# A change to a kernel

A Trainium2 kernel in raw Bass. Each change is traced through the code before it is run; then its result is given, and at the end why.

## The inputs

From the reference program:

~~~python
D_MODEL = 1024
BATCH = 1
SEQ = 256
DEPTH = 1
GRID_W = 64
CTX_LEN = 256
A_HEADS = 8
A_HEAD_DIM = 64
D_A = A_HEADS * A_HEAD_DIM
LORA_W = 64
LORA_A = 64
LORA_G = 128
B_HEADS = 8
B_HEAD_DIM = 64
D_B = B_HEADS * B_HEAD_DIM
WIN_H = 8
WIN_W = 16
N_EXPERTS = 16
N_GROUPS = 4
EXPERTS_PER_GROUP = N_EXPERTS // N_GROUPS
TOP_K = 2
D_EXPERT = 512
RMS_EPS = 1e-6
GN_EPS = 64e-5
IN_SPLITS = (D_A, D_A, D_A, 2 * LORA_W, 2 * LORA_A, LORA_G, D_B, D_B, D_B, D_MODEL, D_MODEL)
IN_COLS = sum(IN_SPLITS)
IN_OFFSETS = tuple(int(o) for o in np.cumsum(IN_SPLITS)[:-1])
DEPTH_2 = 2
HEAD_DIM = 64
Q_BLOCK = 128
MIX_W = 256
N_BRANCH = 4
SB_HEADS = 4
NSA_HEADS = 4
NSA_GATES = 3
CMP_LEN = 32
CMP_STRIDE = 16
SEL_LEN = 64
SEL_TOPK = 16
WINDOW = 512
RET_HEADS = 4
RET_CHUNK = 128
GLA_HEADS = 4
GLA_DK = 32
GLA_DV = 64
GLA_LOWRANK = 16
GLA_TAU = 16.0
GLA_CHUNK = 64
PEER_HEADS = 8
N_KEYS = 128
N_EXPERTS_2 = N_KEYS * N_KEYS
PEER_TOPK = 16
PEER_QDIM = 256
PEER_BLOCK = 128
LN_EPS = 1e-5
def setup_inputs(seed=0):
    out = dict(first_inputs(seed))
    for name, value in second_inputs(seed + 1).items():
        if name != "x":
            out[name + "_2"] = value
    return out
def setup_inputs(seed=0):
    import zlib
    import numpy as np
    out = dict(_drawn_inputs(seed))
    spreads = {}
    factors = {'rw_w_lora_b': 4.612,
     'rw_k_a': 3.291,
     'rw_ln_g': 3.457,
     'rw_ln_b': 5.805,
     'na_q_g': 6.798,
     'na_k_g': 8.0,
     'na_rpb': 3.301,
     'nsa_cmp_pos_2': 5.32,
     'ret_gn_g_2': 26.851,
     'ret_gn_b_2': 25.591,
     'gla_w_alpha_2': 4.84,
     'gla_b_alpha_2': 8.0,
     'gla_norm_g_2': 24.931,
     'nsa_cmp_wk_2': 3.187}
    for name, (base, spread) in spreads.items():
        noise = np.random.default_rng([zlib.crc32(name.encode()), seed]).standard_normal(out[name].shape)
        drawn = base * np.exp(spread * noise) if base else spread * noise
        out[name] = jnp.asarray(drawn.astype(out[name].dtype))
    for name, factor in factors.items():
        out[name] = (out[name] * factor).astype(out[name].dtype)
    return out
~~~

## The kernel

This version passes the check below. Parts that the changes do not touch are left out, as marked.

~~~python
from contextlib import ExitStack
import numpy as np
import concourse.bass as bass
from concourse import mybir
F32 = mybir.dt.float32
F32R = mybir.dt.float32r
U32 = mybir.dt.uint32
I32 = mybir.dt.int32
ALU = mybir.AluOpType
ACT = mybir.ActivationFunctionType
AX = mybir.AxisListType.X
P = 128
D = 1024
# ... lines 14 to 21 left out
NH = 8
HD = 64
PAIRS = NH // 2
CH = 64
# ... lines 26 to 50 left out
class Core:
    def __init__(self, nc, ctx):
        self.nc, self.ctx = nc, ctx
        self.bank = [ctx.enter_context(nc.psum_tensor(f"bank{i}", [P, 512], F32)) for i in range(8)]
        self.ring = ctx.enter_context(nc.sbuf_tensor("ring", [P, RING, TILE], F32))
    def keep(self, name, shape, dt=F32):
        return self.ctx.enter_context(self.nc.sbuf_tensor(name, shape, dt))
# ... lines 58 to 87 left out
    S = Stage(nc, name)
# ... lines 89 to 97 left out
        ins = pe.matmul(out, lhsT, rhs, start=(n == 0), stop=(n == len(terms) - 1))
    return ins
def keep_busy(pe, C, out, n):
    for _ in range(n):
# ... lines 102 to 114 left out
    S = Stage(C.nc, name)
# ... lines 116 to 125 left out
def linear(C, name, tiles, jobs, kt=KT, extra=None, pairs=(), ahead=(), lead=None, loaded=0, ring=RING, beside=None):
    nc = C.nc
    S = Stage(nc, name)
# ... lines 129 to 132 left out
    last = {job[0]: j + 1 for j, job in enumerate(jobs)}
# ... lines 134 to 143 left out
        _, _, cols, turned, _, _, n, _, _, _ = jobs[j]
        return C.bank[j % NB][0:cols if turned else n, 0:n if turned else cols]
    with ExitStack() as local:
        w2 = local.enter_context(nc.sbuf_tensor(name + "_halves", [P, 2, 2, TILE], F32R)) if any(halves) else None
        with nc.Block() as block:
            @block.sync
            def _(sp):
                for n, src in enumerate(tiles):
# ... lines 152 to 154 left out
                    if old >= 0:
                        if halves[old]:
                            S.wait(sp, "low", nth[old] + 1)
                        if plain[old]:
                            S.wait(sp, "product", last[old])
# ... lines 160 to 166 left out
            def _(pe):
                at = -1
                keep_busy(pe, C, C.bank[NB - 1][:, :], 3)
                S.wait(pe, "acts_low", len(pairs))
                for j, (tile, c0, cols, turned, acts, t0, n, _, _, _) in enumerate(jobs):
                    if tile != at:
                        at = tile
# ... lines 174 to 194 left out
            def _(act):
                def high(i):
                    n = split_at[i]
                    arrived(act, n)
                    if i >= 2:
                        act.wait_ge(S["product"], last[split_at[i - 2]])
# ... lines 201 to 250 left out
def opening(C, A, consts, mod, M, g1, gc, xT, xc, xn, square):
    nc = C.nc
    S = Stage(nc, "opening")
    early = 4
    ones = C.sq["ones"]
    both = lambda a, k: a[:, k % 4, :]
    with ExitStack() as local:
        row = local.enter_context(nc.sbuf_tensor("mod_rows", [2, MOD_FIRST * 256], F32))
        rstd = local.enter_context(nc.sbuf_tensor("x_rstd", [P, ALL], F32))
        with nc.Block() as block:
# ... lines 261 to 328 left out
            def _(dve):
# ... lines 330 to 338 left out
                S.link(dve, dve.tensor_tensor(mod[:, 0:n, :], C.bank[4][:, 0:2 * n].rearrange("p (m c) -> p m c", c=2),
                                              M["bias"][:, 0:n].unsqueeze(2).broadcast_to([P, n, 2]), ALU.add), "mod")
# ... lines 341 to 344 left out
ROWS1, ROWS2 = 3 * NH, 2 * NH
def head_scales(C, A, Z, W, Q, weights):
    nc = C.nc
    S = Stage(nc, "heads")
    bank = C.bank
    kk = W["kk"]
    with ExitStack() as local:
# ... lines 352 to 357 left out
        with nc.Block() as block:
# ... lines 359 to 364 left out
            def _(pe):
# ... lines 366 to 377 left out
                for n in range(10):
                    if n >= 6:
                        pe.wait_ge(S["taken"], n - 5)
                    pe.wait_ge(S["inverse1" if n < 6 else "inverse2"], 1)
                    for q in range(2):
                        b = 2 * n + q
                        rows, to = (root1[:, :], back[:, b, :]) if n < 6 else (root2[:, :], back[:, b - 12, :])
                        ins = pe.matmul(bank[2 + n % 6][:, q * SEQ:(q + 1) * SEQ], to, rows, start=True, stop=True)
                    ins.then_inc(S["back"], 1)
            @block.scalar
            def _(act):
                for n in range(10):
                    if n < 2:
                        src = wide(Z["q"], n)
                    elif n < 6:
# ... lines 393 to 404 left out
            def _(dve):
# ... lines 406 to 419 left out
                for n in range(10):
# ... lines 421 to 428 left out
                    elif n < 6:
# ... lines 430 to 435 left out
                    ins.then_inc(S["taken"], 1)
        S.close()
SIDES = ("fwd", "bwd")
def delta(C, Z, W, B):
    nc = C.nc
    STEPS = 4
    stages = [Stage(nc, f"delta{n}") for n in range(STEPS)]
    UN = 2 * NH
    SQ = 5
    CC = 2
    bank = C.bank
    def tile(n, d):
        return (1, 0, 3, 2)[n] if d else n
    def tok(n, d):
        return slice(P * tile(n, d), P * tile(n, d) + P)
    def lat(n, d):
        return slice(P * tile(n, d) - CTX, P * tile(n, d) - CTX + P)
    def half(i):
        return slice(CH * i, CH * i + CH)
    def cols(h):
        return slice(HD * h, HD * h + HD)
    def units(a, d):
        return a[:, d * NH:(d + 1) * NH]
    qr, bb, kn, btok, ktok = B["qr"], B["bb"], B["kn"], B["btok"], B["ktok"]
    ein, eneg, tmp = B["ein"], B["eneg"], B["tmp"]
    X, MP, RQ, NT, FT, HB, ZT, SH = B["X"], B["MP"], B["RQ"], B["NT"], B["FT"], B["HB"], B["ZT"], B["SH"]
    V, yT = Z["v"], W["y"]
    groups = [(d, p) for d in range(2) for p in range(PAIRS)]
    NG = len(groups)
    quads = ((0, 0), (1, 1), (0, 1), (1, 0))
    def unit(d, p, i, c):
# ... lines 467 to 473 stand in the diff
    now = lambda n, i: (2 * n + i) % 3
    chunk = lambda i, d: i if d == 0 else 1 - i
    with nc.Block() as block:
        @block.tensor
        def _(pe):
            def project(n):
                S = stages[n]
                for d in range(2):
                    r = half(d)
                    if n:
                        pe.wait_ge(stages[n - 1]["masked"], 2)
                    product(pe, bank[6 + d][:, :], [(Z["lw"][r, tok(n, d)], W["wb"][r, :]),
                                                    (C.sq["ones"][r, :], W["w0"][r, :])]).then_inc(S["wl"], 1)
            def rates(n):
                S = stages[n]
                for d in range(2):
                    r = half(d)
                    if n:
                        pe.wait_ge(stages[n - 1]["masked"], 4)
                    for p in range(PAIRS):
                        ins = product(pe, rate_bank(n, d)[:, p * P:(p + 1) * P],
                                      [(W["ab"][r, p * P:(p + 1) * P], Z["la"][r, tok(n, d)])])
                    ins.then_inc(S["al"], 1)
            def logs(n):
                S = stages[n]
                for d, side in enumerate(SIDES):
                    pe.wait_ge(S["sig"], d + 1)
                    if n:
                        pe.wait_ge(stages[n - 1]["tok"], 6)
# ... lines 503 to 509 left out
            for step in range(STEPS):
                S = stages[step]
                latent = step >= 2
                last = step + 1 == STEPS
                for d in range(2):
                    pe.wait_ge(S["operands"], d + 1)
                    if step and d:
                        if latent and step > 2:
                            pe.wait_ge(stages[step - 1]["y"], 2)
                        else:
                            pe.wait_ge(stages[step - 1]["hb"], 4)
                    for q in range(2):
                        if d:
                            pe.wait_ge(S["x"], 2 * q + 2)
                        elif step and q:
                            pe.wait_ge(stages[step - 1]["state"], 4)
                        elif step > 2:
                            pe.wait_ge(stages[step - 1]["y_own_out"], 8)
                        for p in range(2 * q, 2 * q + 2):
                            for n, src in enumerate((bb, kn)):
                                for i, c in quads:
                                    at = (p % 2) * 256 + n * 128
                                    out = xbank(d, q, i ^ c)[half(c), at:at + 128]
                                    query = qr[half(i), d, p, :].rearrange("p (a c t) -> p a c t", a=2, c=CC)[:, :, c, :]
# ... lines 534 to 543 left out
                if not last:
                    project(step + 1)
                def products():
                    for d in range(2):
                        if not last:
                            pe.wait_ge(stages[step + 1]["sig"], d + 1)
                        for p in range(PAIRS):
                            for i, c in quads:
                                u = unit(d, p, i, c)
                                ins = pe.matmul(bank[6 + d][half(c), cols(u % NH)], X[half(c), u, 2, :],
                                                V[half(c), tile(step, d), cols(2 * p + i)], start=True, stop=True)
                        ins.then_inc(S["w"], 1)
                def turn_tokens():
                    for n, (d, what) in enumerate(turns):
                        pe.wait_ge(S["tails"], 2 * d + 2)
                        if n >= 4:
                            pe.wait_ge(S["tok"], n - 3)
                        elif n >= 2:
                            pe.wait_ge(S["w_out"], n - 1)
                        elif not last:
                            pe.wait_ge(stages[step + 1]["a"], n + 1)
                        for p in range(PAIRS):
# ... lines 566 to 603 stand in the diff
                        products()
                        turn_tokens()
                    elif s == 1 and not last:
                        logs(step + 1)
                for b in range(4):
# ... lines 609 to 618 stand in the diff
                for d in range(2):
                    for p in range(PAIRS):
                        for i, c in quads:
                            at = (d * PAIRS + p) * CH
                            ins = pe.matmul(bank[6 + (i ^ c)][half(i), at:at + CH], NT[half(c), unit(d, p, i, c), 0:CH],
                                            btok[half(c), d, cols(2 * p + i)], start=True, stop=True)
                ins.then_inc(S["factor"], 1)
                if not last:
                    pe.wait_ge(stages[step + 1]["decays"], 4)
                for d in range(2):
                    for p in range(PAIRS):
                        for i, c in quads:
                            h, at = 2 * p + i, (d * PAIRS + p) * CH
                            out = bank[4 + (i ^ c)][half(i), at:at + CH]
# ... lines 633 to 637 left out
                def advance(i):
                    for d in range(2):
                        if i:
                            pe.wait_ge(S["state"], d + 1)
                        elif step:
                            pe.wait_ge(stages[step - 1]["state"], 3 + d)
# ... lines 644 to 653 left out
                if latent:
                    for d in range(2):
                        for p in range(PAIRS):
                            for i, c in quads:
                                at = (d * PAIRS + p) * CH
                                ins = pe.matmul(bank[2 + (i ^ c)][half(i), at:at + CH], NT[half(c), unit(d, p, i, c), 0:CH],
                                                X[half(c), unit(d, p, i, c), 1, :], start=True, stop=True)
                    ins.then_inc(S["z"], 1)
                advance(1)
                if latent:
                    for d in range(2):
                        for p in range(PAIRS):
                            for i, c in quads:
                                u, at = unit(d, p, i, c), (d * PAIRS + p) * CH
                                out = bank[6 + (i ^ c)][half(i), at:at + CH]
                                pe.matmul(out, V[half(c), tile(step, d), cols(2 * p + i)], X[half(c), u, 3, :], start=True,
                                          stop=False, skip_group_check=True)
                                ins = pe.matmul(out, NT[half(c), u, CH:2 * CH], X[half(c), u, 1, :], start=False, stop=True,
# ... lines 672 to 675 left out
                    for d in range(2):
                        pe.wait_ge(S["state"], d + 1)
                        for p in range(PAIRS):
                            for c in range(CC):
                                for i in range(2):
                                    ins = pe.matmul(bank[4 + d][half(i), p * P + c * CH:p * P + c * CH + CH],
                                                    SH[half(i), now(step, chunk(c, d)), d, p, :], ZT[half(i), d, p, half(c)],
# ... lines 683 to 685 left out
        def _(pool):
            for step in (2, 3):
                S = stages[step]
                pool.wait_ge(S["operands"], 2)
                if step > 2:
                    pool.wait_ge(stages[step - 1]["y_state"], 2)
                pool.tensor_copy(ZT[:, :, :, :], qr[:, :, :, P:2 * P]).then_inc(S["queries"], 1)
        @block.scalar
        def _(act):
            def sigmoids(n):
                S = stages[n]
# ... lines 697 to 699 left out
            def gains(n):
                S = stages[n]
                for d in range(2):
                    act.wait_ge(S["al"], d + 1)
                    if n:
                        act.wait_ge(stages[n - 1]["operands"], d + 1)
# ... lines 706 to 709 left out
            def decays(n):
                S = stages[n]
                for d in range(2):
                    act.wait_ge(S["logs"], d + 1)
                    if n:
                        act.wait_ge(stages[n - 1]["whole"], 4)
                    for dst, scale in ((ein, 1.0), (eneg, -1.0)):
                        act.activation(dst[:, d, :, :].rearrange("p a c -> p (a c)"), bank[4 + d][:, :], ACT.Exp,
                                       scale=scale).then_inc(S["decays"], 1)
            sigmoids(0)
            gains(0)
            decays(0)
            for step in range(STEPS):
                S = stages[step]
                latent = step >= 2
                last = step + 1 == STEPS
# ... lines 726 to 738 stand in the diff
                        if not last:
                            gains(step + 1)
                        for n, (d, what) in enumerate(turns):
                            act.wait_ge(S["turned"], n + 1)
                            src = tbank(n)[:, :]
                            if what == "q":
                                for j in range(2):
                                    to = units(RQ, d)[:, :, 0:CH].rearrange("p (a j) t -> p a j t", j=2)[:, :, j, :]
                                    of = src.rearrange("p (a i c) -> p a i c", a=PAIRS, i=2)
                                    act.activation(to[half(0)], of[half(0), :, j, :], ACT.Copy)
                                    ins = act.activation(to[half(1)], of[half(1), :, 1 - j, :], ACT.Copy)
                            else:
                                ins = act.activation((btok if what == "b" else ktok)[:, d, :], src, ACT.Copy)
                            ins.then_inc(S["tok"], 1)
# ... lines 753 to 759 left out
                if latent:
                    act.wait_ge(S["y_own"], 1)
                    for i, c in quads:
                        for d in range(2):
                            at = lat(step, d).start + CH * c
                            act.activation(yT[half(i), d, :, at:at + CH],
# ... lines 766 to 768 left out
        def _(dve):
            def blend(n, d):
                S = stages[n]
                a = W["a"][:, d, :, :]
                dve.wait_ge(S["a"], d + 1)
                if n:
                    dve.wait_ge(stages[n - 1]["turned"], 3 * d + 1)
# ... lines 776 to 779 left out
                dve.tensor_tensor(kn[:, d, :, :], tmp[:, d, :, :], Z["k"][:, :, tok(n, d)], ALU.mult)\
                   .then_inc(S["kdir"], 1)
                dve.tensor_tensor(bb[:, d, :, :], a, W["kk"][:, :, tok(n, d)], ALU.mult).then_inc(S["kka"], 1)
            def operands(n, d):
                S = stages[n]
                parts = lambda a: a.rearrange("p a (c t) -> p a c t", c=CC)
                query, key, grown = parts(qr[:, d, :, 0:P]), parts(W["kk"][:, :, tok(n, d)]), parts(ein[:, d, :, :])
                edge, inner, outer = ((slice(0, 1), slice(1, CH), slice(0, CH - 1)) if d == 0 else
                                      (slice(CH - 1, CH), slice(0, CH - 1), slice(1, CH)))
                dve.wait_ge(S["decays"], 2 * d + 2)
                if n:
                    dve.wait_ge(stages[n - 1]["turned"], 6)
# ... lines 792 to 794 left out
                if n >= 2:
                    if n > 2:
                        dve.wait_ge(stages[n - 1]["queries"], 1)
# ... lines 798 to 807 left out
            dve.memset(SH[:, 0, :, :, :], 0.0).then_inc(stages[0]["zero"], 1)
# ... lines 809 to 812 left out
            for step in range(STEPS):
                S = stages[step]
                latent = step >= 2
                last = step + 1 == STEPS
                def whole(d):
                    return ein[:, d, :, CH - 1 if d == 0 else 0:P:CH]
                def tails(d):
                    decay = whole(d).unsqueeze(3).broadcast_to([P, PAIRS, CC, CH])
                    parts = lambda a: a[:, d, :, :].rearrange("p a (c t) -> p a c t", c=CC)
# ... lines 822 to 824 left out
                for d in range(2):
                    for q in range(2):
                        dve.wait_ge(S["pairs"], 2 * d + q + 1)
                        for j in range(2):
                            u = d * NH + 4 * q + j
                            dve.tensor_tensor(X[:, u:u + 3:2, :, :].rearrange("p u (n a) t -> p u n a t", n=2)[:, :, :, 0:w, :],
                                              xbank(d, q, j)[:, :].rearrange("p (u n a t) -> p u n a t", u=2, n=2, a=2)
                                              [:, :, :, 0:w, :],
                                              C.masks[:, 2 * d:2 * d + w, :].unsqueeze(1).unsqueeze(1)
                                              .broadcast_to([P, 2, 2, w, CH]), ALU.mult).then_inc(S["x"], 1)
                    for j in range(2):
                        dve.tensor_tensor(units(MP, d)[:, j::2, 0, :],
                                          mbank(d, j)[:, 0:256].rearrange("p (a t) -> p a t", a=PAIRS),
                                          C.masks[:, 2 * (1 - d), :].unsqueeze(1).broadcast_to([P, PAIRS, CH]), ALU.mult)\
# ... lines 839 to 846 stand in the diff
                    dve.wait_ge(S["w"], d + 1)
                    dve.tensor_copy(units(RQ, d)[:, :, CH:2 * CH], bank[6 + d][:, :].rearrange("p (h t) -> p h t", h=NH))\
                       .then_inc(S["w_out"], 1)
                for d in range(2):
                    for c in range(CC):
                        dve.tensor_tensor(FT[:, c, d, :, :], C.masks[:, 4, :].unsqueeze(1).broadcast_to([P, PAIRS, CH]),
                                          whole(d)[:, :, c:c + 1].broadcast_to([P, PAIRS, CH]), ALU.mult)\
                           .then_inc(S["whole"], 1)
                if not last:
                    for d in range(2):
# ... lines 857 to 873 stand in the diff
                dve.wait_ge(S["whole"], 4)
                for i, c in quads:
                    f = FT[half(i), c, :, :, :].rearrange("p d a t -> p (d a t)")
                    dve.tensor_tensor(f, f, bank[6 + (i ^ c)][half(i), :], ALU.add).then_inc(S["ft"], 1)
                def state(i):
                    for d in range(2):
# ... lines 880 to 885 left out
                if latent:
                    dve.wait_ge(S["z"], 1)
                    dve.wait_ge(S["queries"], 1)
                    for i, c in quads:
                        dve.tensor_tensor(ZT[half(i), :, :, half(c)], ZT[half(i), :, :, half(c)],
# ... lines 891 to 902 left out
    nc.clear_and_free_semaphores([sem for S in stages for sem in S.sems.values()])
    nc.all_engine_barrier()
def head_norm(C, name, src, dst, eps, gain, shift, centred, nt=PAIRS, cols=SEQ):
    nc = C.nc
    S = Stage(nc, name)
    half = nt * cols // 512
    with ExitStack() as local:
# ... lines 910 to 913 left out
        with nc.Block() as block:
# ... lines 915 to 925 left out
            def _(act):
                for i in range(half):
                    c = slice(i * 512, (i + 1) * 512)
# ... lines 929 to 936 left out
            def _(dve):
                if centred:
                    for i in range(half):
                        c = slice(i * 512, (i + 1) * 512)
# ... lines 941 to 945 left out
                for i in range(half):
                    c = slice(i * 512, (i + 1) * 512)
# ... lines 948 to 959 left out
def close(C, A, Z, y, ya, yb, gates, xT, mod, g2, h2, router):
    nc = C.nc
    S = Stage(nc, "close")
    bank = C.bank
# ... lines 964 to 969 left out
    with ExitStack() as local:
        sb = lambda name, shape, dt=F32: local.enter_context(nc.sbuf_tensor(name, shape, dt))
        gb = sb("g_lora", [P, NH * HD])
        pick, back, root = sb("y_pick", [P, 12, ROWS1]), sb("y_back", [NH, PAIRS, P]), sb("y_root", [NH, SEQ])
# ... lines 974 to 979 left out
        with nc.Block() as block:
            @block.sync
            def _(sp):
                for dst, src in ((gb[:, :], A["rw_g_lora_b"]), (pick[:, :, :], A["head_pick"]),
                                 (back[:, :, :], A["head_back"][0:NH, 0:PAIRS, :])):
# ... lines 985 to 987 left out
                for n in range(4):
                    if n >= 2:
                        sp.wait_ge(S["pair"], 2 * (n - 1))
                    sp.dma_start(out_tile(n), A["w_out"][n]).then_inc(S[f"out{n}"], 16)
# ... lines 992 to 995 left out
            def _(pe):
                for p in range(PAIRS):
                    for t in range(TT):
                        ins = pe.transpose(bank[p // 2][:, (p % 2) * SEQ + t * P:(p % 2) * SEQ + (t + 1) * P],
                                           Z["v"][:, TT + t, p * P:(p + 1) * P], C.sq["ident"])
                ins.then_inc(S["v_turned"], 1)
                for n in range(2):
                    pe.wait_ge(S["ya"], n + 1)
# ... lines 1004 to 1060 left out
            def _(act):
# ... lines 1062 to 1071 left out
                for n in range(2):
                    act.wait_ge(S["centred"], n + 1)
                    act.activation(sq[:, n, :], two(ya, 2 * n), ACT.Square).then_inc(S["squares"], 1)
# ... lines 1075 to 1098 left out
            def _(dve):
# ... lines 1100 to 1112 left out
                for n in range(2):
                    a = slice(2 * n, 2 * n + 2)
                    dve.tensor_tensor(ya[:, a, :], y[:, 0, a, :], y[:, 1, a, :], ALU.add).then_inc(S["ya"], 1)
# ... lines 1116 to 1118 left out
                for n in range(2):
                    dve.wait_ge(S["sum"], n + 1)
                    dve.wait_ge(S["ya"], n + 1)
# ... lines 1122 to 1183 left out
def na_attention(C, A, Z, Q, qn, kn, yb):
    nc = C.nc
    S = Stage(nc, "na")
    units = [(h, t) for h in range(NH) for t in range(TT)]
# ... lines 1188 to 1290 left out
def moe(C, A, h2, rw, rb, xT, mod):
    nc = C.nc
    S = Stage(nc, "moe")
# ... lines 1294 to 1314 left out
    with ExitStack() as local:
# ... lines 1316 to 1327 left out
        at = sb("r_at", [P, TT])
# ... lines 1329 to 1338 left out
        tok = sb("h2_tokens", [P, TT, 2, D], F32R)
# ... lines 1340 to 1350 left out
        with nc.Block() as block:
# ... lines 1352 to 1384 left out
            def _(pe):
# ... lines 1386 to 1435 left out
                pe.wait_ge(S["summed"], TT)
# ... lines 1437 to 1570 left out
            def _(dve):
# ... lines 1572 to 1639 left out
                for i in range(4):
                    c = slice((i % 2) * 512, (i % 2) * 512 + 512)
                    dve.wait_ge(S["tok_high"], i + 1)
                    dve.tensor_tensor(tok[:, i // 2, 1, c], sums(i // 2, i % 2)[:, :],
                                      tok[:, i // 2, 0, c].bitcast(F32), ALU.subtract).then_inc(S["tok_low"], 1)
# ... lines 1645 to 1655 left out
                for t in range(TT):
                    dve.tensor_reduce(four[:, t, :], sel[:, t, :].rearrange("p (g e) -> p e g", g=4), AX, ALU.add)\
                       .then_inc(S["summed"], 1)
# ... lines 1659 to 1707 left out
def first_block(C, A, xT, consts):
    nc = C.nc
    with ExitStack() as outer:
# ... lines 1711 to 1722 left out
        ya, yb = yab[:, 0:PAIRS, :], yab[:, PAIRS:2 * PAIRS, :]
        with ExitStack() as mid:
            sm = lambda name, shape: mid.enter_context(nc.sbuf_tensor(name, shape, F32))
            Z = {"r": sm("z_r", [P, PAIRS, SEQ]), "k": sm("z_k", [P, PAIRS, ALL]),
                 "v": sm("z_v", [P, 4, NH * HD]), "lw": sm("z_lw", [P, ALL]), "la": sm("z_la", [P, ALL]),
                 "lg": sm("z_lg", [P, SEQ]), "q": sm("z_q", [P, PAIRS, SEQ]), "kb": sm("z_kb", [P, PAIRS, ALL]),
                 "vb": sm("z_vb", [P, 4, NH * HD])}
            Q = {"pick": sm("head_pick", [P, 12, ROWS1]), "back": sm("head_back", [P, 12, P])}
            with ExitStack() as local:
# ... lines 1732 to 1739 left out
                sides = ((slice(0, CTX), gc, 1), (slice(CTX, ALL), g1, 0))
# ... lines 1741 to 1804 left out
            with ExitStack() as local:
                sl = lambda name, shape: local.enter_context(nc.sbuf_tensor(name, shape, F32))
                W = {"kk": C.ring[:, 5, :].rearrange("p (a c) -> p a c", a=PAIRS),
                     "a": sl("w_a", [P, 2, PAIRS, P]), "sig": sl("w_sig", [P, 2, NH * HD]),
                     "y": Z["vb"][:, :, :].rearrange("p a (b c) -> p (a b) c", c=SEQ)
                                          .rearrange("p (d a) c -> p d a c", d=2),
                     "wb": sl("lora_w", [P, NH * HD]), "ab": sl("lora_a", [P, NH * HD]),
                     "w0": sl("w0", [P, NH * HD])}
# ... lines 1813 to 1816 left out
                na_attention(C, A, Z, Q, Z["q"], Z["kb"], yb)
                with ExitStack() as inner:
                    si = lambda name, shape: inner.enter_context(nc.sbuf_tensor(name, shape, F32))
                    in_kb = lambda n: Z["kb"][:, n:n + 2, :].rearrange("p a c -> p (a c)")
                    in_ring = lambda n, m: C.ring[:, n:n + m, :].rearrange("p a c -> p (a c)")
                    B = {"qr": si("b_qr", [P, 2, PAIRS, 2 * P]), "btok": si("b_btok", [P, 2, NH * HD]),
# ... lines 1823 to 1829 stand in the diff
                         "NT": in_ring(3, 1).rearrange("p (u t) -> p u t", t=2 * CH),
                         "FT": in_ring(4, 1)[:, 0:8 * P].rearrange("p (c d a t) -> p c d a t", d=2, c=2, a=PAIRS),
                         "HB": in_ring(4, 1)[:, 8 * P:16 * P].rearrange("p (c n) -> p c n", c=2),
                         "bb": in_kb(0).rearrange("p (d a c) -> p d a c", d=2, a=PAIRS),
                         "kn": in_kb(2).rearrange("p (d a c) -> p d a c", d=2, a=PAIRS)}
                    delta(C, Z, W, B)
            close(C, A, Z, W["y"], ya, yb, gates, xT, mod, g2, h2,
# ... lines 1837 to 1842 left out
TOPK = 16
# ... lines 1844 to 1851 left out
def mixers(C, A, l_, v2, V, xT, mg, o, spare):
    nc = C.nc
    S = Stage(nc, "mix")
# ... lines 1855 to 1859 left out
    units = [(t, h) for t in range(TT) for h in range(H4)]
    N = len(units)
    NC = N_CMP
    NCH = SEQ // CH
    dk = 32
    bank = C.bank
    branch = [o[:, 2 * i:2 * i + 2, :] for i in range(4)]
    flat = lambda a: a[:, :, :].rearrange("p a t -> p (a t)")
    rows = lambda h: slice(HD * (h % 2), HD * (h % 2) + HD)
    half = lambda i: slice(CH * i, CH * i + CH)
    with ExitStack() as local:
# ... lines 1871 to 1894 left out
        last = sb("gla_last", [P, NCH])
# ... lines 1896 to 1924 left out
        def weave(step, lanes):
            for at, lane in lanes:
                for _ in range(at.count(step)):
                    next(lane)
        with nc.Block() as block:
# ... lines 1930 to 2155 left out
            def _(act):
# ... lines 2157 to 2263 left out
                def exp(n):
                    act.wait_ge(S["max"], n + 1)
                    for b in range(2):
                        part = sc[:, n % 2, b * SEQ:(b + 1) * SEQ]
# ... lines 2268 to 2304 left out
            def _(dve):
# ... lines 2306 to 2456 left out
                def normalise(n):
# ... lines 2458 to 2461 left out
                    for b in range(2):
                        part = sc[:, n % 2, b * SEQ:(b + 1) * SEQ]
                        dve.tensor_scalar(part, part, rs[:, n, b:b + 1], None, ALU.mult).then_inc(S["probs"], 1)
# ... lines 2465 to 2493 left out
def merge_peer(C, A, l_, V, x1, mg, o, zh, spare):
    nc = C.nc
    S = Stage(nc, "peer")
    NB = 4
    PAIR = KT // 2
    bank = C.bank
# ... lines 2500 to 2506 left out
    groups = []
# ... lines 2508 to 2523 left out
    with ExitStack() as local:
# ... lines 2525 to 2546 left out
        part = sb("peer_part", [P, 2, TOPK], U32)
# ... lines 2548 to 2564 left out
        use = [place[:j + 1].count(place[j]) for j in range(ROWS)]
# ... lines 2566 to 2574 left out
        with nc.Block() as block:
# ... lines 2576 to 2743 left out
            def _(act):
# ... lines 2745 to 2785 left out
                def totals(t):
                    for c in range(2):
                        act.wait_ge(S["combined"], 2 * t + c + 1)
                        part = y[:, t, c * 512:(c + 1) * 512]
                        act.activation(part, part, ACT.Copy, accum_out=total[:, t, c:c + 1]).then_inc(S["total"], 1)
# ... lines 2791 to 2803 left out
                act.activation(alpha[:, :], C.sq["ident"], ACT.Copy, scale=DN_ALPHA).then_inc(S["alpha"], 1)
# ... lines 2805 to 2835 left out
                for q, (g, i, j0, size) in enumerate(groups):
# ... lines 2837 to 2840 left out
                    if q >= 2:
                        act.wait_ge(S["sums"], groups[q - 1][2])
# ... lines 2843 to 2875 left out
            def _(dve):
# ... lines 2877 to 3006 left out
                def combine(t):
                    dve.wait_ge(S["sums"], (t + 1) * PH * TOPK)
                    for c in range(2):
                        cols = slice(c * 512, (c + 1) * 512)
# ... lines 3011 to 3015 left out
                    S.link(dve, dve.tensor_tensor(mean[:, t:t + 1], total[:, t, 0:1], total[:, t, 1:2], ALU.add), "both")
                    dve.tensor_scalar(mean[:, t:t + 1], mean[:, t:t + 1], -1.0 / D, None, ALU.mult).then_inc(S["mean"], 1)
                def scaled(t, parts):
# ... lines 3019 to 3021 left out
                    for c in range(parts):
                        part = y[:, t, c * 512:(c + 1) * 512]
                        dve.tensor_scalar(part, part, spread[:, t:t + 1], shift[:, t:t + 1], ALU.mult, ALU.add)\
# ... lines 3025 to 3030 left out
                for q, (g, i, j0, size) in enumerate(groups):
# ... lines 3032 to 3073 left out
def layer(C, A, l_, xT):
    nc = C.nc
    with ExitStack() as outer:
# ... lines 3077 to 3079 left out
        V = {name: v2[:, at:at + n] for name, (at, n) in VEC2_AT.items()}
# ... lines 3081 to 3095 left out
    VEC2_COLS += _n
def build(nc, A, out):
    with ExitStack() as ctx:
        C = Core(nc, ctx)
        square = C.keep("square", [P, len(SQUARE), P])
        C.sq = {k: square[:, i, :] for i, k in enumerate(SQUARE)}
# ... lines 3102 to 3108 stand in the diff
            C.v[name] = vec[:, at:at + n]
        xT = C.keep("xT", [P, KT, SEQ])
        consts = [(square[:, :, :], A["square"]), (epst[:, :], A["eps"]), (C.masks[:, :, :], A["masks"]),
                  (vec[:, :], A["vec"]), (xT[:, :, :], A["xT"])]
        first_block(C, A, xT, consts)
        second_block(C, A, xT)
        S = Stage(nc, "end")
# ... lines 3116 to 3135 left out
def window_bias(rpb):
# ... lines 3137 to 3140 left out
    return np.ascontiguousarray(rpb[:, drow, dcol].reshape(NH, TT, P, SEQ))
# ... lines 3142 to 3145 left out
    m = np.where(inside, 0.0, NEG).astype(np.float32)
    return np.ascontiguousarray(np.tile(m, (4, 4)).reshape(TT, P, SEQ).transpose(1, 0, 2))
def lay_out(I):
    f = {k: np.asarray(v) for k, v in I.items()}
    A = {}
    A["square"], A["eps"] = square_array(), eps_array()
# ... lines 3152 to 3158 stand in the diff
           "lnin_g": f["ln_in_g_2"], "lnin_b": f["ln_in_b_2"]}
    v = np.zeros((P, VEC_COLS), np.float32)
    for name, (at, n) in VEC_AT.items():
        if name in vec:
            v[:, at:at + n] = columns(vec[name])
    A["vec"] = v
# ... lines 3165 to 3180 left out
    w0 = np.zeros((P, NH * HD), np.float32)
# ... lines 3182 to 3201 left out
    tok = np.arange(SEQ)[:, None]
    end = np.arange(N_CMP)[None, :] * 16 + 31
    cb = np.where(tok >= end, -slopes[:, None, None] * (tok - end), NEG)
# ... lines 3205 to 3229 left out
    A["w_out"] = by_column(f["w_out"][0:1])
# ... lines 3231 to 3237 left out
    for i in range(L):
        for name, (at, n) in VEC2_AT.items():
            v[i, :, at:at + n] = i * KEYS * KEYS if name == "offset" else columns(f[vec2[name]][i])
# ... lines 3241 to 3255 left out
~~~

## The check

Each version is built for the chip and then run in the instruction-level simulator with its race detector on. The run must end, and the outputs must be finite and agree with the reference within bounds. A version can fail by a data race, a semaphore race, a deadlock, NaN or inf, wrong values, a read of memory that it has not written, or a refusal by the build. The simulator fills memory that was never written with NaN and refuses most reads of bytes that still belong to an earlier tile. The race detector takes semaphore waits and drains, with what follows from them, as order. Queue order serves between TensorE's matmuls and transposes, except in the row-tile case below; on another engine it does not order a compute instruction's write after an earlier compute instruction's read, whatever the distance. It also counts as data races, when nothing orders them, two engines on one PSUM bank and 32-partition quadrant, reads included; two matmuls from different row tiles of one tiling mode into one bank and quadrant; and two Pool instructions in which different Q7 cores both read or both write the same 16 partitions, the cores being counted from each operand's start partition. A wait on an engine's compute instruction covers its earlier compute instructions. Most reads of SBUF or PSUM bytes last written under another tensor's name are refused, padding included.

## Change 1, to the kernel above

~~~diff
--- before.py
+++ after.py
@@ -467,7 +467,11 @@
         return d * NH + 2 * p + (i ^ c)
     xbank = lambda d, q, j: bank[(2, 3, 0, 1)[2 * q + j]]
     mbank = lambda d, j: bank[6 - 2 * d + j]
-    rbank = lambda g: bank[g % 4]
+    rbank = lambda s, b: bank[b % 4 if s < 2 else b]
+    batch = lambda b: slice(2 * groups[b - b % 2][1] + groups[b][0] * NH + b % 2,
+                            2 * groups[b - b % 2][1] + groups[b][0] * NH + b % 2 + 3, 2)
+    def lies(i, s, c):
+        return c ^ (i & (s - 1) & 1) if s else c
     tbank = lambda t: bank[4 + t % 4]
     rate_bank = lambda n, d: bank[4 + d if n else d]
     turns = [(d, what) for d in range(2) for what in ("b", "k", "q")]
@@ -566,38 +570,42 @@
                             src = {"b": tmp[:, d, p, :], "k": eneg[:, d, p, :], "q": qr[:, d, p, 0:P]}[what]
                             ins = pe.transpose(tbank(n)[:, p * P:(p + 1) * P], src, C.sq["ident"])
                         ins.then_inc(S["turned"], 1)
-                def taken(n):
-                    if n < NG:
-                        pe.wait_ge(S["power"], n + 1)
-                    else:
-                        pe.wait_ge(S["summed"], n - NG + 1)
+                def taken(s, b):
+                    if s < SQ:
+                        pe.wait_ge(S["power"], s * NG + b + 1)
+                    pe.wait_ge(S["summed"], s * NG + b + 1)
+                def emptied(s, b):
+                    if s < 2 and b >= 4:
+                        taken(s, b - 4)
+                    elif s == 1 or s == 2 and b < 4:
+                        taken(s - 1, b + 4)
+                    elif s == 2:
+                        pe.wait_ge(S["tok"], len(turns))
+                        pe.wait_ge(S["w_out"], 2)
+                        if not last:
+                            pe.wait_ge(stages[step + 1]["decays"], 4)
+                def square_round(s, k):
+                    powers = ([(1, 0, 0)] if s < SQ else []) + ([(0, 1, 1)] if s < SQ - 1 else []) + \
+                             ([(2, 3, 2)] if s else [])
+                    for q in range(2):
+                        for left, right, at in powers:
+                            for i in range(2):
+                                u = groups[2 * k + q][0] * NH + 2 * groups[2 * k + q][1] + i
+                                out = rbank(s, 2 * k + i)[:, q * 192 + at * CH:q * 192 + (at + 1) * CH]
+                                for c in range(CC):
+                                    h, to = half(lies(i, s, c)), half(lies(i, min(s + 1, SQ), c))
+                                    part = lambda n: X[h, u, 0, :] if s == 0 and n == 1 else MP[h, u, n, :]
+                                    ins = pe.matmul(out[to], part(left), part(right), start=True, stop=True)
+                    ins.then_inc(S["round"], 1)
                 for s in range(SQ + 1):
-                    for g, (d, p) in enumerate(groups):
-                        n = s * NG + g
+                    for k in range(NG // 2):
                         if s == 0:
-                            pe.wait_ge(S["start"], d + 1)
+                            pe.wait_ge(S["start"], groups[2 * k][0] + 1)
                             pe.wait_ge(S["x"], 8)
                         else:
-                            taken(n - NG)
-                        if n >= 4:
-                            taken(n - 4)
-                        for i in range(2):
-                            u = d * NH + 2 * p + i
-                            out = rbank(n)[:, i * 192:(i + 1) * 192]
-                            for c in range(CC):
-                                r = half(c)
-                                m = MP[r, u, 0, :]
-                                mt = X[r, u, 0, :] if s == 0 else MP[r, u, 1, :]
-                                if s < SQ:
-                                    ins = pe.matmul(out[r, 0:CH], mt, m, start=True, stop=True)
-                                if s == 0:
-                                    ins = pe.matmul(out[r, CH:2 * CH], m, mt, start=True, stop=True)
-                                elif s < SQ - 1:
-                                    ins = pe.matmul(out[r, CH:3 * CH], m, MP[r, u, 1:3, :].rearrange("p a t -> p (a t)"),
-                                                    start=True, stop=True)
-                                else:
-                                    ins = pe.matmul(out[r, 2 * CH:3 * CH], m, MP[r, u, 2, :], start=True, stop=True)
-                        ins.then_inc(S["round"], 1)
+                            taken(s - 1, 2 * k + 1)
+                        emptied(s, 2 * k + 1)
+                        square_round(s, k)
                     if s == 0:
                         if not last:
                             rates(step + 1)
@@ -609,10 +617,10 @@
                     d = b // 2
                     pe.wait_ge(S["tok"], 3 * d + 3)
                     pe.wait_ge(S["w_out"], d + 1)
-                    pe.wait_ge(S["summed"], (SQ - 1) * NG + max(2 * b + 2, b + 5))
+                    pe.wait_ge(S["summed"], SQ * NG + 2 * b + 2)
                     for u in range(4 * b, 4 * b + 4):
                         for c in range(CC):
-                            ins = pe.matmul(bank[b][half(c), (u % 4) * P:(u % 4) * P + P], MP[half(c), u, 2, :],
+                            ins = pe.matmul(bank[b][half(c), (u % 4) * P:(u % 4) * P + P], MP[half(c), u, 3, :],
                                             RQ[half(c), u, :], start=True, stop=True)
                     ins.then_inc(S["solved"], 1)
                 pe.wait_ge(S["nt"], 4)
@@ -726,13 +734,12 @@
                 if not last:
                     sigmoids(step + 1)
                 for s in range(SQ):
-                    for g, (d, p) in enumerate(groups):
-                        n = s * NG + g
-                        act.wait_ge(S["round"], n + 1)
-                        u = d * NH + 2 * p
-                        w = 2 if s < SQ - 1 else 1
-                        act.activation(MP[:, u:u + 2, 0:w, :], rbank(n)[:, 0:384].rearrange("p (u a t) -> p u a t", u=2, a=3)
-                                       [:, :, 0:w, :], ACT.Copy).then_inc(S["power"], 1)
+                    to, of = (slice(0, 2), slice(0, 2)) if s < SQ - 1 else (slice(3, 4), slice(2, 3))
+                    for b in range(NG):
+                        act.wait_ge(S["round"], s * (NG // 2) + b // 2 + 1)
+                        act.activation(MP[:, batch(b), to, :], rbank(s, b)[:, 0:384]
+                                       .rearrange("p (u a t) -> p u a t", u=2, a=3)[:, :, of, :], ACT.Copy)\
+                           .then_inc(S["power"], 1)
                     if s == 1 and not last:
                         decays(step + 1)
                     if s == 0:
@@ -839,8 +846,22 @@
                            .then_inc(S["masked"], 1)
                     dve.wait_ge(S["x"], 4 * d + 4)
                     dve.wait_ge(S["masked"], 2 * d + 2)
-                    dve.tensor_tensor(units(MP, d)[:, :, 2, :], C.masks[:, 4, :].unsqueeze(1).broadcast_to([P, NH, CH]),
+                    dve.tensor_tensor(units(MP, d)[:, :, 3, :], C.masks[:, 4, :].unsqueeze(1).broadcast_to([P, NH, CH]),
                                       units(X, d)[:, :, 0, :], ALU.subtract).then_inc(S["start"], 1)
+                def advance_sums(s, b):
+                    dve.wait_ge(S["round"], s * (NG // 2) + b // 2 + 1)
+                    of = rbank(s, b)[:, 0:384].rearrange("p (u a t) -> p u a t", u=2, a=3)
+                    if s == SQ:
+                        ins = dve.tensor_copy(MP[:, batch(b), 3, :], of[:, :, 2, :])
+                    elif s in (0, SQ - 1):
+                        ins = dve.tensor_tensor(MP[:, batch(b), 2, :], of[:, :, 0, :],
+                                                C.masks[:, 4, :].unsqueeze(1).broadcast_to([P, 2, CH]), ALU.add)
+                    else:
+                        ins = dve.tensor_tensor(MP[:, batch(b), 2:4, :], of[:, :, 0:3:2, :],
+                                                C.masks[:, 4:6, :].unsqueeze(1).broadcast_to([P, 2, 2, CH]), ALU.add)
+                    ins.then_inc(S["summed"], 1)
+                for b in range(NG):
+                    advance_sums(0, b)
                 for d in range(2):
                     tails(d)
                 for d in range(2):
@@ -857,17 +878,8 @@
                         blend(step + 1, d)
                 dve.wait_ge(S["start"], 2)
                 for s in range(1, SQ + 1):
-                    for g, (d, p) in enumerate(groups):
-                        n = s * NG + g
-                        u = d * NH + 2 * p
-                        dve.wait_ge(S["round"], n + 1)
-                        if s < SQ:
-                            dve.wait_ge(S["power"], n + 1)
-                        if s > 1:
-                            dve.wait_ge(S["summed"], n - 2 * NG + 1)
-                        dve.tensor_tensor(MP[:, u:u + 2, 2, :], MP[:, u:u + 2, 2, :],
-                                          rbank(n)[:, 0:384].rearrange("p (u a t) -> p u a t", u=2, a=3)[:, :, 2, :],
-                                          ALU.add).then_inc(S["summed"], 1)
+                    for b in range(NG):
+                        advance_sums(s, b)
                     if s in (2, 3) and not last:
                         operands(step + 1, s - 2)
                 dve.wait_ge(S["factor"], 1)
@@ -1823,7 +1835,7 @@
                          "ktok": si("b_ktok", [P, 2, NH * HD]), "ein": si("b_ein", [P, 2, PAIRS, P]),
                          "eneg": si("b_eneg", [P, 2, PAIRS, P]),
                          "tmp": Z["q"][:, :, :].rearrange("p a (d c) -> p d a c", d=2),
-                         "MP": si("b_mp", [P, 2 * NH, 3, CH]), "ZT": si("b_z", [P, 2, PAIRS, P]),
+                         "MP": si("b_mp", [P, 2 * NH, 4, CH]), "ZT": ya.rearrange("p a (d c) -> p d a c", d=2),
                          "SH": si("b_state", [P, 3, 2, PAIRS, CH]),
                          "X": in_ring(0, 2).rearrange("p (u a t) -> p u a t", a=4, t=CH),
                          "RQ": in_ring(2, 1).rearrange("p (u t) -> p u t", t=2 * CH),
@@ -3102,7 +3114,7 @@
         C.wide = square[:, 0:4, :].rearrange("p a c -> p (a c)")
         epst = C.keep("eps", [P, len(EPS)])
         C.eps = [epst[:, i:i + 1] for i in range(len(EPS))]
-        C.masks = C.keep("masks", [P, 5, CH])
+        C.masks = C.keep("masks", [P, 6, CH])
         vec = C.keep("vec", [P, VEC_COLS])
         C.v = {}
         for name, (at, n) in VEC_AT.items():
@@ -3152,7 +3164,8 @@
     c = constants_square()
     compact = lambda m: np.concatenate([m[0:CH, 0:CH], m[CH:P, CH:P]], 0)
     A["masks"] = np.ascontiguousarray(np.stack(
-        [compact(c["m_" + s + "_" + e]) for s in SIDES for e in ("ex", "in")] + [compact(c["ident"])], 1))
+        [compact(c["m_" + s + "_" + e]) for s in SIDES for e in ("ex", "in")] +
+        [compact(c["ident"]), compact(0 * c["ident"])], 1))
     vec = {"norm1_g": f["norm1_g"][0], "norm2_g": f["norm2_g"][0], "k_k": f["rw_k_k"][0], "k_a": f["rw_k_a"][0],
            "a0": f["rw_a0"][0].reshape(-1), "r_k": f["rw_r_k"][0].reshape(-1), "ln_g": f["rw_ln_g"][0],
            "ln_b": f["rw_ln_b"][0], "q_g": np.tile(f["na_q_g"][0], NH), "k_g": np.tile(f["na_k_g"][0], NH),
~~~

### Trace

1. The diff, hunk by hunk:
 - `rbank(s, b)`: banks 0-3 for s<2, banks 0-7 after. `batch(b)` gives two units; `lies` gives the partition half.
 - PE: `taken`, `emptied` and `square_round` replace the 48 per-group rounds. `round` now rises 4 per s; `summed` now rises 8 per s from s=0.
 - PE solve: wait `summed` at `SQ * NG + 2*b + 2`, lhsT slot 3 of `MP`.
 - ACT: copies batches, `power` +1 each; slots 0:2, or slot 3 at s=4.
 - DVE: start value goes to slot 3; `advance_sums` is new, for s=0 early and s=1..5 later.
 - `MP` grows to 4 slots; `ZT` moves onto `ya`; `masks` becomes 6, with a zero plane.

2. Does `batch` match what PE writes? For b=1: start 2*0+0+1=1, stop 4, step 2, so units 1 and 3. PE with k=0, i=1: q=0 gives u=1 at column 0, q=1 gives u=3 at column 192, bank `rbank(s, 1)`. For b=6 (d=1): start 2*2+8+0=12, units 12 and 14; PE k=3: groups 6,7, i=0 gives 12 and 14. They match, and 384 fp32 fit one 512-column bank.

3. Do the halves follow? For i=1, `lies` is c at s=0,1, c^1 at s=2, c at 3, c^1 at 4, c at 5. Round 1 reads half c and writes c^1; round 2 reads c^1 and writes c; round 5 reads and writes c. Every slot moves together, and `masks[:, 4]` is an identity on both halves, so adding it after a swap is right. The solve reads half c of slot 3, consistent with round 5.

4. Is the arithmetic kept? Old: S plus (power)^T S. New slot 2 is power plus identity, and `(2, 3, 2)` forms slot2^T times slot3, the same sum. s=0 writes slot 2 from column block 0 plus I. s=1..3 write slots 2:4 from blocks 0 and 2 plus planes 4:6 (identity, zero). At s=4 ACT writes slot 3 from block 2 and DVE writes slot 2 from block 0; at s=5 DVE copies block 2 to slot 3. Every block read is written: at s=4 block 1 is absent and nothing reads it. The values hold.

5. Two row tiles in one bank and quadrant? Within one batch, parity i fixes the map from input half to output half, so each quadrant has one row tile. In round 1, i=1, output half 1 always comes from row half 0. Across rounds, `taken` stands between. At s=2, k=0 waits `taken(1, 5)`, covering batches 4 and 5 that used banks 0 and 1. From s=3, the wait on batch 2k+1 of s-1 covers both banks. No clash there.

6. Are banks 4-7 free at s=2, k=2? `emptied(2, 5)` waits `tok` 6, `w_out` 2 and the next stage's `decays` 4. These cover the turned tokens in 4-7, the products in 6 and 7, and the logs in 4 and 5. Does this wait close a cycle? ACT issues `decays` after its s=1 copies, which need `round` 8, already issued. Its `whole` 4 comes from DVE after `advance_sums(0, ...)`, tails and `w_out`; those need rounds 1-4 and `products`, issued after s=0. No cycle appears in the printed lines.

7. At s=0, k=2, PE waits `taken(0, 1)`: `power` 2 and `summed` 2. DVE reaches `advance_sums(0, 0)` after the `start` work and needs only `round` 1. This proceeds.

8. ACT and DVE now evacuate the same batch. What orders these two readers of one bank? For s=0, b=0, PE increments `round` to 1 after filling banks 0 and 1. ACT: `act.wait_ge(S["round"], s * (NG // 2) + b // 2 + 1)` waits for 1, then reads `rbank(0, 0)[:, 0:384]`, bank 0, all four quadrants. DVE: `dve.wait_ge(S["round"], s * (NG // 2) + b // 2 + 1)` also waits for 1, then reads block 0 of bank 0.

9. Could another wait order them? The removed block held `if s < SQ: dve.wait_ge(S["power"], n + 1)`, which put DVE behind the ACT copy. No `power` wait stands in `advance_sums`, and ACT has no `summed` wait in its batch loop. PE's `taken` joins both engines, but only for later batches. DVE's earlier waits (`x`, `masked`) precede and concern other work.

10. A middle trip: s=2, b=5, bank 5. ACT waits `round` 2*4+2+1=11 and reads slots 0:2; DVE waits 11 and reads blocks 0 and 2. Again nothing is between them. Last shared trip: s=4, b=7, both wait for 20 and read bank 7. At s=5 only DVE reads, so it is clean.

11. Does reading alone make it a fault? The check counts two engines on one bank and 32-partition quadrant, reads included. The Trainium skill's PSUM page says ScalarE-read with VectorE-read raises a collision even on disjoint columns, mostly with wrong reader data.

12. The SBUF destinations do not clash: ACT writes slots 0:2 while DVE writes 2 or 2:4; at s=4 ACT writes 3 and DVE writes 2. PE's next round waits both semaphores, so the right operands are read.

13. `ZT` on `ya`: [P,4,256] splits to [P,2,4,128], as before. Pool writes it whole before DVE updates it. The printed `close` lines write `ya` before its squares are read. `masks` plane 5 is filled by the constants' DMA from a six-plane array. `tensor_copy` and `tensor_tensor` each have one PSUM source and an SBUF target, legal on DVE.

14. Weighing: algebra, swaps, bank reuse and progress hold. The unordered pair on bank 0 at step 0, s=0 exists on every run and repeats for every shared batch. The forecast is a PSUM bank conflict between the ACT copy and the DVE sum.

Verdict before the run: it fails with a data race (chance of passing: 4 in 100).

### Result

The version failed with a data race.

~~~text
PsumBankConflict: PSUM bank conflict (core 0): Activation READ(bank0) and the earlier DVE READ(bank0) both use PSUM bank 0, partitions 0-31, and nothing orders them: the earlier instruction is DVE instruction #341 and engine Activation is only synchronized with DVE instructions through #337.
Prior Instruction I-7373 : DVE TensorTensor wait:S[delta0_round]>=1 out=[dt.float32@b_mp_set+128:[[4096, 128], [512, 2], [1, 64]]] in=[dt.float32@bank0_set:[[512, 128], [192, 2], [1, 64]], dt.float32@masks_set+256:[[384, 128], [0, 2], [1, 64]]] op=AluOpType.add  update:S[delta0_summed]++1
Current Instruction I-6782 : ACT Activation wait:S[delta0_round]>=1 out=[dt.float32@b_mp_set:[[4096, 128], [512, 2], [1, 128]]] in=[dt.float32@bank0_set:[[512, 128], [192, 2], [1, 128]], 0, 1, 0] func=ActivationFunctionType.Copy  update:S[delta0_power]++1
~~~

## Trying a fix

Steps 8 and 9 found it: DVE's block 0 read and ACT's `MP` copy of bank0 both wait only `delta0_round` >= 1, so DVE #341 is unordered past #337. `advance_sums` must regain the deleted `power` wait, at s * NG + b + 1, for every s below `SQ`.

~~~diff
--- before.py
+++ after.py
@@ -851,4 +851,6 @@
                 def advance_sums(s, b):
                     dve.wait_ge(S["round"], s * (NG // 2) + b // 2 + 1)
+                    if s < SQ:
+                        dve.wait_ge(S["power"], s * NG + b + 1)
                     of = rbank(s, b)[:, 0:384].rearrange("p (u a t) -> p u a t", u=2, a=3)
                     if s == SQ:
~~~

ACT adds one `power` per batch, so the wait puts each DVE read after the copy of that bank; PE still joins both before a refill. The risk is a cycle, chiefly at s=0, now ahead of `tails`. ACT's s=0 copies need only `round` after `sigmoids`, and PE already waits on them. Later copies need `turned`, `whole` and `logs`, all reachable without a later sum. A fault hidden in the bank or slot reuse remains possible. Chance of passing: 88 in 100.

The patched version passed the check.

The pass confirms that an order between the two readers clears the report and that the extra wait closes no cycle; the patched version was not run on a chip. It cures the fault and gives up the overlap of copy and sum within a shared batch. "each DVE read" is too wide: at s=5 there is no copy. The forecast's claim about `sigmoids` and `logs` rested partly on left-out lines. No second printed place needs the wait.

## Why change 1 failed

The deciding rule is that two engines on one PSUM bank and 32-partition quadrant need an order, reads included. It comes from the stated check, and the Trainium skill's PSUM page gives it too. Before the change, DVE's wait on `power` supplied that order.

A chip would be harmed where the reads overlap in time, since colliding readers mostly get wrong data. Neither version was run on a chip.

The trace in hindsight. The forecast was right. Step 8 decided it by setting the two identical `round` waits side by side, and step 9 found that the removed `power` wait had no successor. Recounted, steps 2, 3, 5, 7 and 10 hold, including units 1 and 3 for batch 1, and waits of 11 and 20. Step 6 rests partly on the left-out body of `logs`, and step 13 partly on left-out allocations. The patched version keeps the algebra, the half swaps, the bank reuse and `ZT` on `ya`, so its pass settles in the simulator the doubts of steps 3 to 7, 12 and 13.

To carry over. When a change lets ScalarE and VectorE both evacuate the same PSUM batch, or removes a wait of one on the other, check that something orders the two readers wherever they share a bank and 32-partition quadrant, by a wait of one on the other or through a third engine: a shared wait on the matmul orders each after the matmul but not the two against each other.
